# Size of the shared SBUF pool for 256-column activation tiles

A Trainium2 kernel in Tile, reviewed for correctness before it was run.

## The reference

~~~python
import jax, jax.numpy as jnp
from jax import lax
import numpy as np
import math
D_MODEL = 1024
BATCH = 1
SEQ = 256
DEPTH = 1
PLE_DIM = 256
D_CONF = D_MODEL // 2
D_SC = D_MODEL // 2
N_GROUPS_CONF = 8
N_GROUPS_SC = 8
CONF_KERNEL = 31
SC_KERNEL = 3
FFN_KERNEL = 3
D_FF = 2816
EPS = 1e-6
W_IN_COLS = 2 * D_CONF + 3 * D_SC + 2 * D_MODEL
def rmsnorm(x, g):
    xf = x.astype(jnp.float32)
    y = xf * lax.rsqrt(jnp.mean(xf * xf, axis=-1, keepdims=True) + EPS)
    return (y * g.astype(jnp.float32)).astype(x.dtype)
def layernorm(x, g, b):
    xf = x.astype(jnp.float32)
    mu = jnp.mean(xf, axis=-1, keepdims=True)
    var = jnp.mean(jnp.square(xf - mu), axis=-1, keepdims=True)
    y = (xf - mu) * lax.rsqrt(var + EPS)
    return (y * g.astype(jnp.float32) + b.astype(jnp.float32)).astype(x.dtype)
def causal_dwconv(u, w):
    k, c = w.shape
    return lax.conv_general_dilated(
        u, w[:, None, :].astype(u.dtype),
        window_strides=(1,), padding=[(k - 1, 0)],
        dimension_numbers=("NWC", "WIO", "NWC"),
        feature_group_count=c)
def first_inputs(seed: int = 0) -> dict:
    key = jax.random.key(seed)
    ks = jax.random.split(key, 24)
    f32 = jnp.float32
    def dense(k, shape, fan_in):
        return jax.random.normal(k, shape, f32) * (fan_in ** -0.5)
    def gain(k, shape):
        return 1.0 + 0.05 * jax.random.normal(k, shape, f32)
    def small(k, shape):
        return 0.02 * jax.random.normal(k, shape, f32)
    L = DEPTH
    return {
        "x": jax.random.normal(ks[0], (BATCH, SEQ, D_MODEL), f32),
        "p": jax.random.normal(ks[1], (DEPTH, BATCH, SEQ, PLE_DIM), f32),
        "g_mix": gain(ks[2], (L, D_MODEL)),
        "w_in": dense(ks[3], (L, D_MODEL, W_IN_COLS), D_MODEL),
        "b_gate": small(ks[4], (L, 2 * D_MODEL)),
        "conv_a_w": dense(ks[5], (L, CONF_KERNEL, D_CONF), CONF_KERNEL),
        "conv_a_b": small(ks[6], (L, D_CONF)),
        "ln_a_g": gain(ks[7], (L, D_CONF)),
        "ln_a_b": small(ks[8], (L, D_CONF)),
        "w_a_out": dense(ks[9], (L, D_CONF, D_MODEL), D_CONF),
        "conv_b_w": dense(ks[10], (L, SC_KERNEL, D_SC), SC_KERNEL),
        "w_b_out": dense(ks[11], (L, D_SC, D_MODEL), D_SC),
        "w_o": dense(ks[12], (L, D_MODEL, D_MODEL), D_MODEL),
        "g_ffn": gain(ks[13], (L, D_MODEL)),
        "w_up": dense(ks[14], (L, D_MODEL, 2 * D_FF), D_MODEL),
        "conv_f_w": dense(ks[15], (L, FFN_KERNEL, D_FF), FFN_KERNEL),
        "conv_f_b": small(ks[16], (L, D_FF)),
        "w_down": dense(ks[17], (L, D_FF, D_MODEL), D_FF),
        "g_ple": gain(ks[18], (L, D_MODEL)),
        "w_ple": dense(ks[19], (L, PLE_DIM, D_MODEL), PLE_DIM),
        "w_ple_gate": dense(ks[20], (L, D_MODEL, D_MODEL), D_MODEL),
        "g_final": gain(ks[21], (D_MODEL,)),
    }
def first_block(x, p, g_mix, w_in, b_gate, conv_a_w, conv_a_b, ln_a_g, ln_a_b, w_a_out,
              conv_b_w, w_b_out, w_o, g_ffn, w_up, conv_f_w, conv_f_b, w_down,
              g_ple, w_ple, w_ple_gate, g_final):
    o1 = D_CONF
    o2 = o1 + D_CONF
    o3 = o2 + D_SC
    o4 = o3 + D_SC
    o5 = o4 + D_SC
    o6 = o5 + D_MODEL
    for i in range(DEPTH):
        h = rmsnorm(x, g_mix[i])
        z = jnp.einsum("bsd,dn->bsn", h, w_in[i])
        a_val, a_gt = z[..., :o1], z[..., o1:o2]
        sc_b, sc_c, sc_v = z[..., o2:o3], z[..., o3:o4], z[..., o4:o5]
        gate_logits = z[..., o5:] + b_gate[i]
        g_a = jax.nn.sigmoid(gate_logits[..., :D_MODEL])
        g_b = jax.nn.sigmoid(gate_logits[..., D_MODEL:])
        a = a_val * jax.nn.sigmoid(a_gt)
        a = causal_dwconv(a, conv_a_w[i]) + conv_a_b[i]
        a = jax.nn.silu(layernorm(a, ln_a_g[i], ln_a_b[i]))
        y_a = jnp.einsum("bsc,cd->bsd", a, w_a_out[i])
        s = sc_b * causal_dwconv(sc_c * sc_v, conv_b_w[i])
        y_b = jnp.einsum("bsc,cd->bsd", s, w_b_out[i])
        x = x + jnp.einsum("bsd,de->bse", g_a * y_a + g_b * y_b, w_o[i])
        h = rmsnorm(x, g_ffn[i])
        u = jnp.einsum("bsd,df->bsf", h, w_up[i])
        f_gate = causal_dwconv(u[..., :D_FF], conv_f_w[i]) + conv_f_b[i]
        f = jax.nn.gelu(f_gate, approximate=True) * u[..., D_FF:]
        x = x + jnp.einsum("bsf,fd->bsd", f, w_down[i])
        pg = jax.nn.sigmoid(jnp.einsum("bsd,de->bse", rmsnorm(x, g_ple[i]), w_ple_gate[i]))
        x = x + pg * jnp.einsum("bsk,kd->bsd", p[i], w_ple[i])
    return rmsnorm(x, g_final)
HEAD_DIM = 64
SWA_Q_HEADS = 8
SWA_KV_HEADS = 2
SWA_GROUP = SWA_Q_HEADS // SWA_KV_HEADS
WINDOW = 128
DIFF_HEADS = 4
DIFF_V_DIM = 2 * HEAD_DIM
SWA_WIDTH = SWA_Q_HEADS * HEAD_DIM
DIFF_WIDTH = DIFF_HEADS * DIFF_V_DIM
MIX_WIDTH = SWA_WIDTH + DIFF_WIDTH
QA_COLS = SWA_Q_HEADS * HEAD_DIM
KA_COLS = SWA_KV_HEADS * HEAD_DIM
VA_COLS = SWA_KV_HEADS * HEAD_DIM
QB_COLS = DIFF_HEADS * 2 * HEAD_DIM
KB_COLS = DIFF_HEADS * 2 * HEAD_DIM
VB_COLS = DIFF_HEADS * DIFF_V_DIM
IN_COLS = QA_COLS + KA_COLS + VA_COLS + QB_COLS + KB_COLS + VB_COLS
IN_SPLITS = (QA_COLS, QA_COLS + KA_COLS, QA_COLS + KA_COLS + VA_COLS,
             QA_COLS + KA_COLS + VA_COLS + QB_COLS,
             QA_COLS + KA_COLS + VA_COLS + QB_COLS + KB_COLS)
Q_BLOCK = 128
D_FF_2 = 4 * D_MODEL
CONV_WIDTH = 3
def rms_norm(x, g):
    xf = x.astype(jnp.float32)
    xf = xf * lax.rsqrt(jnp.mean(xf * xf, axis=-1, keepdims=True) + EPS)
    return (xf * g.astype(jnp.float32)).astype(x.dtype)
def alibi_slopes(n):
    def pow2(m):
        start = 2.0 ** (-8.0 / m)
        return [start ** (i + 1) for i in range(m)]
    if math.log2(n).is_integer():
        s = pow2(n)
    else:
        c = 2 ** int(math.floor(math.log2(n)))
        s = pow2(c) + pow2(2 * c)[0::2][: n - c]
    return np.array(sorted(s, reverse=True), dtype=np.float32)
def swa_sink_attention(q, k, v, sinks, slopes):
    B, S = q.shape[0], q.shape[1]
    nb = S // WINDOW
    qb = q.reshape(B, nb, WINDOW, SWA_KV_HEADS, SWA_GROUP, HEAD_DIM)
    kb = k.reshape(B, nb, WINDOW, SWA_KV_HEADS, HEAD_DIM)
    vb = v.reshape(B, nb, WINDOW, SWA_KV_HEADS, HEAD_DIM)
    pad = ((0, 0), (1, 0), (0, 0), (0, 0), (0, 0))
    kk = jnp.concatenate([jnp.pad(kb, pad)[:, :-1], kb], axis=2)
    vv = jnp.concatenate([jnp.pad(vb, pad)[:, :-1], vb], axis=2)
    scores = jnp.einsum("bnqhgd,bnkhd->bnhgqk", qb, kk).astype(jnp.float32)
    scores = scores * (HEAD_DIM ** -0.5)
    qpos = jnp.arange(WINDOW)[:, None] + WINDOW
    kpos = jnp.arange(2 * WINDOW)[None, :]
    dist = qpos - kpos
    valid = (dist >= 0) & (dist < WINDOW)
    abs_k = jnp.arange(nb)[:, None, None] * WINDOW + kpos[None] - WINDOW
    valid = valid[None] & (abs_k >= 0)
    sl = slopes.reshape(SWA_KV_HEADS, SWA_GROUP)[:, :, None, None]
    scores = scores - sl * dist.astype(jnp.float32)[None, None]
    scores = jnp.where(valid[None, :, None, None], scores, -jnp.inf)
    sink = jnp.broadcast_to(
        sinks.astype(jnp.float32).reshape(1, 1, SWA_KV_HEADS, SWA_GROUP, 1, 1),
        scores.shape[:-1] + (1,))
    p = jax.nn.softmax(jnp.concatenate([scores, sink], axis=-1), axis=-1)[..., :-1]
    out = jnp.einsum("bnhgqk,bnkhd->bnqhgd", p.astype(v.dtype), vv)
    return out.reshape(B, S, SWA_Q_HEADS * HEAD_DIM)
def diff_attention(q, k, v, lam, slopes, subln_g, lambda_init):
    B, S = q.shape[0], q.shape[1]
    nb = S // Q_BLOCK
    qb = q.reshape(B, nb, Q_BLOCK, DIFF_HEADS, 2, HEAD_DIM).transpose(1, 0, 2, 3, 4, 5)
    kpos = jnp.arange(S)
    def block(args):
        q_blk, i = args
        s = jnp.einsum("bqhmd,bkhmd->bhmqk", q_blk, k).astype(jnp.float32)
        s = s * (HEAD_DIM ** -0.5)
        dist = (i * Q_BLOCK + jnp.arange(Q_BLOCK))[:, None] - kpos[None, :]
        s = s - slopes[None, :, None, None, None] * dist.astype(jnp.float32)
        s = jnp.where(dist >= 0, s, -jnp.inf)
        p = jax.nn.softmax(s, axis=-1)
        p_diff = p[:, :, 0] - lam * p[:, :, 1]
        return jnp.einsum("bhqk,bkhe->bqhe", p_diff.astype(v.dtype), v)
    out = lax.map(block, (qb, jnp.arange(nb)))
    out = out.transpose(1, 0, 2, 3, 4).reshape(B, S, DIFF_HEADS, DIFF_V_DIM)
    out = rms_norm(out, subln_g) * (1.0 - lambda_init)
    return out.reshape(B, S, DIFF_HEADS * DIFF_V_DIM)
def conv_ffn(h, w_up, conv_w, conv_b, w_down):
    u = jnp.einsum("bsd,df->bsf", h, w_up)
    up = jnp.pad(u, ((0, 0), (CONV_WIDTH - 1, 0), (0, 0)))
    S = u.shape[1]
    c = (conv_w[0] * up[:, 0:S] + conv_w[1] * up[:, 1:S + 1]
         + conv_w[2] * up[:, 2:S + 2] + conv_b)
    g, val = jnp.split(c, 2, axis=-1)
    return jnp.einsum("bsf,fd->bsd", jax.nn.gelu(g, approximate=True) * val, w_down)
def second_inputs(seed: int = 0) -> dict:
    key = jax.random.key(seed)
    ks = jax.random.split(key, 18)
    f32 = jnp.float32
    def nrm(k, shape, scale):
        return jax.random.normal(k, shape, f32) * scale
    def gain(k, shape):
        return 1.0 + 0.05 * jax.random.normal(k, shape, f32)
    return {
        "x": nrm(ks[0], (BATCH, SEQ, D_MODEL), 1.0),
        "attn_pre_g": gain(ks[1], (DEPTH, D_MODEL)),
        "w_in": nrm(ks[2], (DEPTH, D_MODEL, IN_COLS), D_MODEL ** -0.5),
        "swa_sinks": nrm(ks[3], (DEPTH, SWA_Q_HEADS), 0.5),
        "swa_out_g": gain(ks[4], (DEPTH, SWA_WIDTH)),
        "diff_lq1": nrm(ks[5], (DEPTH, HEAD_DIM), 0.1),
        "diff_lk1": nrm(ks[6], (DEPTH, HEAD_DIM), 0.1),
        "diff_lq2": nrm(ks[7], (DEPTH, HEAD_DIM), 0.1),
        "diff_lk2": nrm(ks[8], (DEPTH, HEAD_DIM), 0.1),
        "diff_subln_g": gain(ks[9], (DEPTH, DIFF_V_DIM)),
        "w_out": nrm(ks[10], (DEPTH, MIX_WIDTH, D_MODEL), MIX_WIDTH ** -0.5),
        "attn_post_g": gain(ks[11], (DEPTH, D_MODEL)),
        "ffn_pre_g": gain(ks[12], (DEPTH, D_MODEL)),
        "w_up": nrm(ks[13], (DEPTH, D_MODEL, 2 * D_FF_2), D_MODEL ** -0.5),
        "conv_w": nrm(ks[14], (DEPTH, CONV_WIDTH, 2 * D_FF_2), CONV_WIDTH ** -0.5),
        "conv_b": nrm(ks[15], (DEPTH, 2 * D_FF_2), 0.02),
        "w_down": nrm(ks[16], (DEPTH, D_FF_2, D_MODEL), D_FF_2 ** -0.5),
        "ffn_post_g": gain(ks[17], (DEPTH, D_MODEL)),
    }
def second_block(x, attn_pre_g, w_in, swa_sinks, swa_out_g, diff_lq1, diff_lk1, diff_lq2,
              diff_lk2, diff_subln_g, w_out, attn_post_g, ffn_pre_g, w_up, conv_w, conv_b,
              w_down, ffn_post_g):
    B, S = x.shape[0], x.shape[1]
    slopes = jnp.asarray(alibi_slopes(SWA_Q_HEADS + DIFF_HEADS))
    swa_slopes = slopes[:SWA_Q_HEADS]
    diff_slopes = slopes[SWA_Q_HEADS:]
    for layer in range(DEPTH):
        lambda_init = 0.8 - 0.6 * math.exp(-0.3 * layer)
        h = rms_norm(x, attn_pre_g[layer])
        proj = jnp.einsum("bsd,de->bse", h, w_in[layer])
        q_a, k_a, v_a, q_b, k_b, v_b = jnp.split(proj, IN_SPLITS, axis=-1)
        y_a = swa_sink_attention(
            q_a.reshape(B, S, SWA_Q_HEADS, HEAD_DIM),
            k_a.reshape(B, S, SWA_KV_HEADS, HEAD_DIM),
            v_a.reshape(B, S, SWA_KV_HEADS, HEAD_DIM),
            swa_sinks[layer], swa_slopes)
        y_a = rms_norm(y_a, swa_out_g[layer])
        lam = (jnp.exp(jnp.sum(diff_lq1[layer].astype(jnp.float32) * diff_lk1[layer].astype(jnp.float32)))
               - jnp.exp(jnp.sum(diff_lq2[layer].astype(jnp.float32) * diff_lk2[layer].astype(jnp.float32)))
               + lambda_init)
        y_b = diff_attention(
            q_b.reshape(B, S, DIFF_HEADS, 2, HEAD_DIM),
            k_b.reshape(B, S, DIFF_HEADS, 2, HEAD_DIM),
            v_b.reshape(B, S, DIFF_HEADS, DIFF_V_DIM),
            lam, diff_slopes, diff_subln_g[layer], lambda_init)
        mix = jnp.concatenate([y_a, y_b], axis=-1)
        x = x + rms_norm(jnp.einsum("bse,ed->bsd", mix, w_out[layer]), attn_post_g[layer])
        h2 = rms_norm(x, ffn_pre_g[layer])
        f = conv_ffn(h2, w_up[layer], conv_w[layer], conv_b[layer], w_down[layer])
        x = x + rms_norm(f, ffn_post_g[layer])
    return x
def setup_inputs(seed=0):
    out = dict(first_inputs(seed))
    for name, value in second_inputs(seed + 1).items():
        if name != "x":
            out[name + "_2"] = value
    return out
def reference(
    x, p, g_mix, w_in, b_gate, conv_a_w, conv_a_b, ln_a_g, ln_a_b, w_a_out, conv_b_w, w_b_out,
    w_o, g_ffn, w_up, conv_f_w, conv_f_b, w_down, g_ple, w_ple, w_ple_gate, g_final,
    attn_pre_g_2, w_in_2, swa_sinks_2, swa_out_g_2, diff_lq1_2, diff_lk1_2, diff_lq2_2,
    diff_lk2_2, diff_subln_g_2, w_out_2, attn_post_g_2, ffn_pre_g_2, w_up_2, conv_w_2, conv_b_2,
    w_down_2, ffn_post_g_2,
):
    x = first_block(
        x, p, g_mix, w_in, b_gate, conv_a_w, conv_a_b, ln_a_g, ln_a_b, w_a_out, conv_b_w,
        w_b_out, w_o, g_ffn, w_up, conv_f_w, conv_f_b, w_down, g_ple, w_ple, w_ple_gate,
        g_final,
    )
    return second_block(
        x, attn_pre_g_2, w_in_2, swa_sinks_2, swa_out_g_2, diff_lq1_2, diff_lk1_2, diff_lq2_2,
        diff_lk2_2, diff_subln_g_2, w_out_2, attn_post_g_2, ffn_pre_g_2, w_up_2, conv_w_2,
        conv_b_2, w_down_2, ffn_post_g_2,
    )
_drawn_inputs = setup_inputs
def setup_inputs(seed=0):
    import zlib
    import numpy as np
    out = dict(_drawn_inputs(seed))
    spreads = {}
    factors = {'b_gate': 8.0,
     'ln_a_b': 4.768,
     'conv_f_b': 4.076,
     'g_ple': 5.335,
     'diff_lq1_2': 6.161,
     'diff_lk1_2': 5.218,
     'conv_b_2': 3.421,
     'diff_lq2_2': 64.0,
     'diff_lk2_2': 64.0}
    for name, (base, spread) in spreads.items():
        noise = np.random.default_rng([zlib.crc32(name.encode()), seed]).standard_normal(out[name].shape)
        drawn = base * np.exp(spread * noise) if base else spread * noise
        out[name] = __import__('jax').numpy.asarray(drawn.astype(out[name].dtype))
    for name, factor in factors.items():
        out[name] = (out[name] * factor).astype(out[name].dtype)
    return out
~~~

## The kernel before

This version passed the check below.

Parts that the change does not touch are left out, as marked.

~~~python
import heapq
import math
from contextlib import ExitStack
import numpy as np
import concourse.bass as bass
import concourse.tile as tile
from concourse import mybir
from concourse._compat import with_exitstack
from concourse.masks import make_identity
F32 = mybir.dt.float32
F32R = mybir.dt.float32r
AF = mybir.ActivationFunctionType
ALU = mybir.AluOpType
AX = mybir.AxisListType
P = 128
T = 256
DM = 1024
EPS = 1e-6
NEG = -1.0e37
LAMBDA_INIT = 0.8 - 0.6 * math.exp(0.0)
GROUP = 8
def _alibi(n):
# ... lines 23 to 31 left out
SLOPES = _alibi(12)
QA_PERM = [h * 64 + d for c in range(4) for h in (c, c + 4) for d in range(64)]
# ... lines 34 to 74 left out
ORDER = _order()
# ... lines 76 to 83 left out
        if key[0] == "v":
            sizes = [5]
        for b in blocks:
            cur.append(b)
            if len(cur) == (sizes[0] if sizes else GROUP):
                groups.append(cur)
                cur = []
                if sizes:
                    sizes.pop(0)
    return groups
GROUPS = _groups()
NBLK = sum(len(g) for g in GROUPS)
VECS = [
    ("g_mix", 8), ("b_gate", 16), ("conv_a_w", 4 * 31), ("conv_a_b", 4), ("ln_a_g", 4),
    ("ln_a_b", 4), ("conv_b_w", 3 * 4), ("g_ffn", 8), ("conv_f_w", 3 * 22), ("conv_f_b", 22),
    ("g_ple", 8), ("g_final", 8), ("attn_pre_g_2", 8), ("swa_out_g_2", 4),
    ("diff_subln_g_2", 1), ("attn_post_g_2", 8), ("ffn_pre_g_2", 8), ("conv_w_2", 3 * 64),
    ("conv_b_2", 64), ("ffn_post_g_2", 8), ("swa_sinks_2", 8),
    ("diff_lq1_2", 64), ("diff_lk1_2", 64), ("diff_lq2_2", 64), ("diff_lk2_2", 64),
]
VOFF = {}
_o = 0
for _n, _w in VECS:
    VOFF[_n] = _o
    _o += _w
NV = _o
def _dist():
    q = np.arange(P)[:, None]
    k = np.arange(P)[None, :]
    diag = np.where(q >= k, q - k, -NEG).astype(np.float32)
    prev = (q + P - k).astype(np.float32)
    prev_w = np.where(q + P - k < 128, prev, -NEG).astype(np.float32)
    return np.ascontiguousarray(
        np.stack([np.concatenate([diag, prev_w, diag], 1), np.concatenate([diag, prev, diag], 1)], 1)
    )
ACT_SETS = (AF.Sigmoid, AF.Silu, AF.Gelu_apprx_tanh, AF.Exp)
class Plan:
    def __init__(self):
        self.clock = dict.fromkeys(("pe", "dve", "act", "pool", "dma"), 0.0)
        self.written, self.read = {}, {}
        self.now, self.heap, self.waiting, self.n, self.busy = 0.0, [], [], 0, False
        self.fill = {"dve": [], "act": []}
        self.table, self.by = None, {}
    def at(self, tiles):
        return max([self.written.get(t.tensor.name, 0.0) for t in tiles], default=0.0)
    def op(self, eng, cost, outs, ins):
        names = [t.tensor.name for t in outs]
        start = max(self.clock[eng], self.at(ins) + (0.08 if eng == "pe" else 0.0))
        for n in names:
            start = max(start, self.read.get(n, 0.0))
            if eng != "pe" and self.by.get(n) != eng:
                start = max(start, self.written.get(n, 0.0))
        end = start + cost
        self.clock[eng] = end
        lat = {"pe": 0.2, "dma": 1.9}.get(eng, 0.13)
        for n in names:
            self.written[n] = end + lat
            self.by[n] = eng
        for t in ins:
            self.read[t.tensor.name] = max(self.read.get(t.tensor.name, 0.0), end)
        if eng == "pe":
            self.now = max(self.now, end)
        return end
    def spawn(self, gen):
        try:
            y = next(gen)
        except StopIteration:
            return
        if callable(y):
            self.waiting.append((y, gen))
        elif isinstance(y, str):
            self.fill[y].append(gen)
        else:
            self.n += 1
            at = self.now + y if isinstance(y, (int, float)) else self.at(y) - 0.15
            heapq.heappush(self.heap, (at, self.n, gen))
    def _ready(self):
        moved = True
        while moved:
            moved = False
            for i, (c, g) in enumerate(self.waiting):
                if c():
                    del self.waiting[i]
                    self.spawn(g)
                    moved = True
                    break
    def _idle(self, limit):
        for e, gens in self.fill.items():
            if gens and self.clock[e] < limit:
                return e
        return None
    def work(self, until=0.0):
        if self.busy:
            return
        self.busy = True
        self._ready()
        while True:
            limit = max(self.now, until)
            if self.heap and self.heap[0][0] <= limit:
                at, _, g = heapq.heappop(self.heap)
                self.now = max(self.now, at)
                self.spawn(g)
            else:
                e = self._idle(limit + 0.1)
                if e is None:
                    break
                self.now = max(self.now, min(until, self.clock[e]))
                self.spawn(self.fill[e].pop(0))
            self._ready()
        self.busy = False
    def until(self, cond):
        self.busy = True
        self._ready()
        while not cond():
            e = self._idle(self.heap[0][0] if self.heap else math.inf)
            if e is None:
                at, _, g = heapq.heappop(self.heap)
                self.now = max(self.now, at)
                self.spawn(g)
            else:
                self.now = max(self.now, self.clock[e])
                self.spawn(self.fill[e].pop(0))
            self._ready()
        self.busy = False
class Engine:
    def __init__(self, plan, name, eng):
        self.plan, self.name, self.eng = plan, name, eng
    def __getattr__(self, op):
        f = getattr(self.eng, op)
        def call(*args, **kw):
            r = f(*args, **kw)
            out = kw["out"] if "out" in kw else args[0]
            outs = [out] + [kw[k] for k in ("accum_out",) if k in kw]
            rest = list(args[0 if "out" in kw else 1 :]) + [kw[k] for k in kw if k not in ("out", "accum_out")]
            ins = [a for a in rest if hasattr(a, "tensor")]
            self.plan.op(self.name, self.cost(op, out, ins, args, kw), outs, ins)
            return r
        return call
    def cost(self, op, out, ins, args, kw):
        n = math.prod(out.shape[1:])
        p = sum(1 for a in ins if math.prod(a.shape[1:]) == 1)
        if self.name == "pe":
            if op == "transpose":
                return 0.107
            if ins[0].tensor.dtype == F32R:
                return 0.0025 + n / 2400
            return 0.215 if n < 3 else n / 600
        if self.name == "act":
            c = (0.053 if ins[0].tensor.name[:2] == "ps" else 0.095) + 0.00083 * n + 0.095 * p + (0.1 if "accum_out" in kw else 0.0)
            func = args[2] if op == "activation" else None
            if func in ACT_SETS and func != self.plan.table:
                self.plan.table = func
                c += 1.28
            return c
        if self.name == "pool":
            if kw.get("op") == ALU.pow:
                return 0.07 + 0.28 * n
            return 0.14 + 0.00213 * n
        if self.name == "dma":
            return 0.1 + 128 * 4 * n / 360e3
        if op == "tensor_reduce":
            n = math.prod(ins[0].shape[1:])
        if op == "reciprocal":
            return 0.07 + 0.0063 * n
        if op == "tensor_scalar" and ins[0].tensor.name[:2] != "ps":
            return 0.11 + 0.00053 * n
        return 0.067 + 0.00105 * n + (0.06 if op == "scalar_tensor_tensor" and p else 0.0)
@with_exitstack
def block_kernel(ctx: ExitStack, tc: tile.TileContext, w, xT, pT, vec, dist, gpost, out):
    nc = tc.nc
    plan = Plan()
    V, S, G, TE, D = (
        Engine(plan, n, e)
        for n, e in (
            ("dve", nc.vector), ("act", nc.scalar), ("pool", nc.gpsimd), ("pe", nc.tensor), ("dma", nc.sync)
        )
    )
    cpool = ctx.enter_context(tc.tile_pool(name="cpool", bufs=1))
    wpool = ctx.enter_context(tc.tile_pool(name="wpool", bufs=3))
    ap = ctx.enter_context(tc.tile_pool(name="ap", bufs=1))
    ps = ctx.enter_context(tc.tile_pool(name="ps", bufs=8, space=bass.MemoryType.PSUM))
    ctx.enter_context(tc.manual_schedule())
    uid = [0]
    def nm(s):
        uid[0] += 1
        return f"{s}{uid[0]}"
    class Bank:
        def __init__(self):
            self.t = ps.tile([P, 512], F32, tag="ps", name=nm("ps"))
            self.open = False
        def __getitem__(self, k):
            return self.t[k]
        def half(self, i):
            return self.t[:, i * T : (i + 1) * T]
        def pair(self):
            return self.t.rearrange("p (a t) -> p a t", a=2)
        def first(self):
            r = not self.open
            self.open = True
            return r
    NC = 79
    def cf():
        return ap.tile([P, T], F32, tag="c", name=nm("cf"), bufs=NC)
    def cr():
        return ap.tile([P, T], F32R, tag="c", name=nm("cr"), bufs=NC)
    def pair():
        return ap.tile([P, 2, T], F32, tag="pair", name=nm("pair"), bufs=10)
    def small(n, tag="small", bufs=12):
        return ap.tile([P, n], F32, tag=tag, name=nm(tag), bufs=bufs)
    raw, split = {}, {}
    offs = [0]
    for g in GROUPS:
        offs.append(offs[-1] + len(g))
    nload, nsplit, pos = [0], [0], [0, 0]
    LEAD, HL = 4, 6
    pool_lo = [0]
    def ring(tag, i, bufs, dtype):
        t = wpool.tile([P, GROUP * P], dtype, tag=tag, name=f"{tag}{i}", bufs=bufs)
        names[tag, i] = t.tensor.name
        old = names.pop((tag, i - bufs), None)
        plan.read[t.tensor.name] = plan.read.get(old, 0.0)
        return t
    names = {}
    EARLY, LAST2 = 4, 4
    WARMA, WARMB = 8, 14
    POOL_LO, PL1, PL2, LIVE = 8, 0, 0, 4
    def load_to(g):
        while nload[0] <= min(g, len(GROUPS) - 1):
            i = nload[0]
            n = len(GROUPS[i])
            t = ring("raw", i, 4, F32)
            src = w[offs[i] * P * P : offs[i + 1] * P * P].rearrange("(p f) -> p f", p=P)
            D.dma_start(out=t[:, : n * P], in_=src)
            raw[i] = t
            nload[0] += 1
    def split_task(i):
        n = len(GROUPS[i]) * P
        t = raw.pop(i)
        yield [t]
        hi = ring("hi", i, HL, F32R)
        S.copy(hi[:, :n], t[:, :n])
        yield [hi]
        lo = ring("lo", i, HL, F32R)
        e = G if pool_lo[0] and i % 8 < pool_lo[0] else V
        e.tensor_tensor(lo[:, :n], t[:, :n], hi[:, :n].bitcast(F32), op=ALU.subtract)
        split[i] = (hi, lo)
        if i >= 4:
            load_to(i + 4)
    def split_to(g):
        while nsplit[0] <= min(g, len(GROUPS) - 1):
            load_to(nsplit[0])
            plan.spawn(split_task(nsplit[0]))
            nsplit[0] += 1
    def block(b, n=1):
        g, i = pos
        if i == 0:
            split_to(g + LEAD)
            if g not in split:
                plan.until(lambda: g in split)
        assert GROUPS[g][i] == b, (GROUPS[g][i], b)
        hi, lo = split[g]
        r = (hi[:, i * P : (i + n) * P], lo[:, i * P : (i + n) * P])
        i += n
        if i == len(GROUPS[g]):
            split.pop(g)
            g, i = g + 1, 0
        pos[0], pos[1] = g, i
        return r
    def mmul(o, lhsT, rhs, first, last, cost=None):
        TE.matmul(o, lhsT=lhsT, rhs=rhs, start=first, stop=last, skip_group_check=True)
    def run(key, dst, xs, lastk, hook=None):
        for n, b in enumerate(ORDER[key]):
            _, k, m = b
            if hook:
                hook(n, k)
            if xs[k] is None:
                plan.until(lambda: xs[k] is not None)
            wh, wl = block(b)
            xh, xl = xs[k]
            plan.work(plan.at((wh, wl, xh, xl)))
            bank, i = dst[m]
            o = bank.half(i)
            mmul(o, wh, xh, bank.first(), False)
            mmul(o, wh, xl, False, False)
            mmul(o, wl, xh, False, k == lastk)
    vt = cpool.tile([P, NV], F32, name="vt")
    gm = cpool.tile([P, 8], F32, name="gm")
    x = [cf() for _ in range(8)]
    D.dma_start(out=gm, in_=vec[:, VOFF["g_mix"] : VOFF["g_mix"] + 8])
    D.dma_start(out=x[0], in_=xT[0])
    load_to(2)
    D.dma_start(out=x[1], in_=xT[1])
    load_to(3)
    ident = cpool.tile([P, P], F32, name="ident")
    make_identity(nc, ident)
    ones = cpool.tile([P, P], F32, name="ones")
    G.memset(ones, 1.0)
    ones512 = cpool.tile([P, P], F32, name="ones512")
    G.memset(ones512, 1.0 / 512)
    means = {}
    for d in (1024, 512, 128):
        m = cpool.tile([P, 1], F32, name=f"mean{d}")
        G.memset(m, 1.0 / d)
        means[d] = m
    mh = cpool.tile([P, 8], F32, name="mh")
    G.memset(mh, -0.5)
    dt = cpool.tile([P, 2, 3 * P], F32, name="dt")
    def preload(func):
        S.activation(small(1, "pre", 1), mh[:, :1], func)
    pt = [None, None]
    def vec1(name, i):
        return vt[:, VOFF[name] + i : VOFF[name] + i + 1]
    def split_task2(src, store, i):
        hi, lo = cr(), cr()
        S.copy(hi, src)
        yield [hi]
        V.tensor_tensor(lo, src, hi.bitcast(F32), op=ALU.subtract)
        store[i] = hi, lo
    def lo_scaled(src, hi, scale, store, i, s=None):
        yield [hi]
        lo = cr()
        V.scalar_tensor_tensor(lo, src, scale, hi.bitcast(F32), op0=ALU.mult, op1=ALU.subtract)
        store[i] = hi, lo
        if s is not None:
            plan.spawn(s.later(src))
    class Sum:
        def __init__(self, n, eng=None):
            self.acc, self.left, self.eng = None, n, eng or G
        def add(self, t):
            if self.acc is None:
                self.acc = t
            else:
                n = cf()
                self.eng.tensor_tensor(n, self.acc, t, op=ALU.add)
                self.acc = n
            self.left -= 1
        def square(self, src, **kw):
            t = cf()
            S.activation(t, src, AF.Square, **kw)
            self.add(t)
        def later(self, src, **kw):
            yield "act"
            self.square(src, **kw)
        def done(self):
            return self.left == 0
        def mean(self, q, d, col=0):
            for h in range(2):
                TE.matmul(
                    q[:, col + h : col + h + 1], lhsT=self.acc[:, h * P : (h + 1) * P], rhs=means[d],
                    start=True, stop=True,
                )
    def rstd(src, n, add=None):
        v = small(n)
        V.tensor_scalar(v, src, EPS, None, op0=ALU.add)
        r = small(n)
        G.tensor_tensor(r, v, mh[:, :n], op=ALU.pow)
        return r
    def spread_mm(q, r2):
        for h in range(2):
            TE.matmul(
                q[:, h * P : (h + 1) * P], lhsT=r2[:, h : h + 1].to_broadcast([P, P]), rhs=ident,
                start=True, stop=True,
            )
    def norm_task(s, d, box, keep=True):
        yield s.done
        yield [s.acc]
        q = Bank()
        s.mean(q, d)
        yield [q.t]
        r = rstd(q[:, :2], 2)
        yield [r]
        spread_mm(q[:, T:], r)
        if keep:
            yield [q.t]
            o = cf()
            S.copy(o, q[:, T:])
            box[0] = o
        else:
            box[0] = q[:, T:]
    def bc2(r):
        return r.unsqueeze(1).to_broadcast([P, 2, T])
    def evac_pair(q, r):
        u = pair()
        V.tensor_tensor(u, q.pair(), bc2(r), op=ALU.mult)
        return u
    s1, r1 = Sum(8), [None]
    xs = [None] * 8
    def take_x(c):
        hi, lo = cr(), cr()
        S.activation(hi, x[c], AF.Identity, scale=gm[:, c : c + 1])
        yield [hi]
        V.scalar_tensor_tensor(lo, x[c], gm[:, c : c + 1], hi.bitcast(F32), op0=ALU.mult, op1=ALU.subtract)
        xs[c] = (hi, lo)
        yield "act"
        s1.square(x[c])
    plan.spawn(norm_task(s1, DM, r1))
    xn = [None] * 8
    def xn_task():
        yield lambda: r1[0] is not None
        yield [r1[0]]
        ts, hs = [], []
# ... lines 485 to 768 left out
    gsq = ap.tile([P, 8, 2], F32, tag="gsq", name="gsq", bufs=1)
# ... lines 770 to 858 left out
    def sc_tile(tag, bufs):
        return ap.tile([P, 3 * P], F32, tag=tag, name=nm(tag), bufs=bufs)
# ... lines 861 to 931 left out
    def swa_task():
# ... lines 933 to 938 left out
        for g in range(2):
            pts = []
            for b in range(3):
# ... lines 942 to 945 left out
                t = ap.tile([P, 512], F32, tag="pT", name=nm("pT"), bufs=4)
# ... lines 947 to 962 left out
        for b in range(2):
            yield [yo[b].t]
            sq = ap.tile([P, 512], F32, tag="pT", name=nm("pT"), bufs=4)
# ... lines 966 to 1011 left out
    for tt in range(2):
        vv.append(cpool.tile([P, 640], F32, name=f"vv{tt}"))
# ... lines 1014 to 1110 left out
    for p in range(4):
        sq = ap.tile([P, 512], F32, tag="pT", name=nm("pT"), bufs=4)
# ... lines 1113 to 1204 left out
    def last_task(tt):
        sm = small(2)
        ogs = [pair().rearrange("p a t -> p (a t)") for i in range(2)]
        for i in range(2):
            yield lambda: ended[1 + tt] > i
            t = ap.tile([P, 512], F32, tag="pT", name=nm("pT"), bufs=4)
# ... lines 1211 to 1221 left out
        for i in range(2):
            t = ap.tile([P, 512], F32, tag="pT", name=nm("pT"), bufs=4)
# ... lines 1224 to 1289 left out
def kernel(**inputs):
# ... lines 1291 to 1294 left out
    args = [
        nc.dram_tensor(f"{k}_in", list(v.shape), mybir.dt.from_np(v.dtype), kind="ExternalInput").ap()
        for k, v in arrays.items()
    ]
    out = nc.dram_tensor("out_0", [T, DM], F32, kind="ExternalOutput").ap()
# ... lines 1300 to 1305 left out
~~~

## The change

The kernel runs both blocks with activations laid out as 128 features by 256 tokens. Every fp32 activation from `cf()` and every float32r half from `cr()` takes a slot of one shared tag, "c", in pool `ap`. The change sets the number of slots to 40 in place of 79. This lowers the tag's SBUF footprint from 79 KiB to 40 KiB per partition, while the instruction stream and the arithmetic stay the same.

~~~diff
--- before.py
+++ after.py
@@ -280,9 +280,9 @@
         def first(self):
             r = not self.open
             self.open = True
             return r
-    NC = 79
+    NC = 40
     def cf():
         return ap.tile([P, T], F32, tag="c", name=nm("cf"), bufs=NC)
     def cr():
         return ap.tile([P, T], F32R, tag="c", name=nm("cr"), bufs=NC)
~~~

## The check

The check is the build for the chip, then a run in the instruction-level simulator with its race detector on. The run must end, and the outputs must be finite and agree with the reference within bounds. The ways it can end:

A. it passes
B. a data race: two accesses to the same memory (SBUF, PSUM or DRAM) that nothing orders, a PSUM bank conflict among them
C. a semaphore race: a wait that different increments can meet, or an increment or clear that is not ordered with a wait and can change what the wait sees
D. deadlock or hang: instructions wait on each other for ever, whether the build finds the cycle, the simulator stops, or the run times out
E. NaN or inf turns up in an output or on the way
F. wrong values: finite, but they differ from the reference by more than the check allows
G. a read of memory that was never written or still holds another tile's data, or an access out of bounds
H. the build refuses the kernel: no space, an operand or instruction that the hardware rules do not allow, or a check of the builder such as low-precision accumulation
I. the chip stops the program with an error

## The review, before the run

**What changes.** `NC` is read only by `cf()` and `cr()` in the shown code, as `bufs=NC` for tag "c". Both make tiles of 256 four-byte elements, so a slot is 1 KiB per partition. `Plan` never consults `NC`. Its order comes from modelled clocks, `plan.until` and `plan.work`, so the emitted order is the one that passed with 79 slots. `tc.manual_schedule()` should keep that order, so the scheduler is not expected to move a last reader ahead of a blocked allocation. The question is whether the peak of simultaneously live "c" tiles is at most 40.

**Live tiles at the start of block one.**
- `x = [cf() for _ in range(8)]` holds 8 tiles. The residual add needs them until `w_o` is evacuated.
- `take_x` makes `hi, lo = cr(), cr()` for each of eight chunks, which is 16 more. `run` reads all eight pairs for each output chunk, so none is free until the last product over `xs`. Running total: 24.
- `s1` adds a square and a running sum, and `norm_task` with `keep=True` adds `o = cf()`. Running total: about 25 to 27.
- `xn_task` waits for `r1[0]` and builds a normalised set. Its lists `ts, hs` and the array `xn` suggest hi and lo for eight chunks, 16 more. If any sweep over `xs` is emitted after it, the count is 8 + 16 + 16 + 1 = 41, already over.

**Live tiles later in block one.** The input projection has 36 output chunks (4 + 4 + 12 + 16). Before its operands can go, some mix of these is alive: the conformer branch as hi/lo (8), the short-convolution branch as hi/lo (8), and up to 16 gate chunks. Computing gates last gives 8 + 16 + 8 + 8 = 40 before `r1`, a temporary or one mixed output. Computing gates first keeps up to 16 sigmoid results; `pair()` has only 10 buffers and is used elsewhere.

**Other phases.**
- Attention: 8 residual, 16 projection operands and 13 q/k chunks make 37 unsplit, or 50 if split.
- First FFN: `f` has 22 chunks, so 44 hi/lo tiles if up finishes before down. Interleaving would avoid that, but the code is not shown.

**Consequence.** A 41st tile needs a slot whose releasing reader stands later in the emitted order. That reader sits behind the blocked writer on its engine, or depends on it through the PE, so the wait closes a cycle. Tile assigns slots at first write and finds this at build.

**Checked and safe.**
- Space: the tag shrinks by 39 KiB per partition and nothing else grows.
- Races and stale reads: Tile derives slot releases from all accessors, so a reused slot waits for its last reader. Fewer slots add waits, and each reused slot still has its own.
- Semaphores: no hand-written increments or waits appear in the shown code.
- PSUM: `ps` still has 8 banks, and `first()` still sets the start flag once per bank. The Trainium skill's page "PSUM — Partial Sum Buffer" says a `first_mm` clears the whole bank in the written quadrants, so one start for both halves is right.
- Weight rings: raw has 4 slots and hi/lo have 6 each, against `LEAD = 4`; unchanged.
- Dtypes: F32 and F32R tiles already shared the tag at equal size.
- Numerics: the same operations in the same order, so values and finiteness cannot move if the build completes.

**Least trust.** `NC = 40` against `x`, `xs`, `xn` and the branch tiles deserves the least trust. A peak of 40 or less would save it. The omitted lines could show that, but residual plus split operands already take 24, leaving 16 slots for everything else.

Chances: A 9%, B 1%, C 1%, D 84%, E 0.5%, F 1%, G 1%, H 2%, I 0.5%.

Forecast: D

## The result

The version deadlocked.

~~~text
DeadlockException: Deadlock detected!
Tile cf102_998 (needed by I-999, InstActivation from kernel.py::214) is waiting for a slot of tag 'c' of pool 'ap' (bufs=40); all of that tag's slots are held by cf100_921, cf1_71, cf2_72, cf3_73, cf4_74, cf5_75, cf66_501, cf67_503, cf6_76, cf7_77, cf80_593, cf81_595, cf82_597, cf83_599, cf88_674, cf89_676, cf8_78, cf90_689, cf91_691, cf93_758, cf94_760, cf96_837, cf97_839, cf99_919, cr50_424, cr52_436, cr53_438, cr55_448, cr56_450, cr58_460, cr59_462, cr61_474, cr62_476, cr64_490, cr65_492, cr74_522, cr75_524, cr77_534, cr78_536, cr79_544.
Tile raw30_1025 (needed by I-1026, InstDMACopy from kernel.py::214) is waiting for a slot of tag 'raw' of pool 'wpool' (bufs=4); all of that tag's slots are held by raw26_876, raw27_908, raw28_946, raw29_979.
If the tiles on a line above must be live at the same time, raise bufs= for their tag or give some of them another tag.
  line 1300, in kernel: with tile.TileContext(nc) as tc:
~~~

## Why

**The fault.** The one changed line is `NC = 40`. It is the `bufs=` of tag "c" in both `cf()` and `cr()`, so plain and float32r activations together share 40 slots. The emitted program needs a 41st tile while 40 are still held.

**The count.** The message lists 40 holders, in three groups.
- `cf1_71` to `cf8_78` are 8 tiles. `nm` counts from 1, and `x = [cf() for _ in range(8)]` is the first call that reaches it, so these are the residual tiles. The reference adds the residual only after `w_o`. The kernel lines for that are left out.
- 16 are `cr` tiles, from `cr50_424` to `cr79_544`. `take_x` draws a pair in one line, `hi, lo = cr(), cr()`, which gives consecutive numbers. `cr50` has no `cr` neighbour among the holders, and `cr77`, `cr78` and `cr79` make a run of three, so the 16 are not simply its eight pairs. They look like another hi/lo set, made partly as in `lo_scaled`, where the low half is allocated later.
- 16 are other `cf` tiles, from `cf66_501` to `cf100_921`.

The sum is 8 + 16 + 16 = 40, and `cf102_998` is the 41st.

**Order.** The waiter is the first write of `cf102_998`, instruction I-999. All holders were allocated before it: their suffixes run from 71 to 921, and the waiter's tile has 998. A slot returns only after every accessor of its tile. The accessors still outstanding therefore stand after I-999 in code order, or are themselves blocked. For `x`, the residual read is one that must come late. I-999 waits for a slot, and the accesses that would release one wait behind I-999, directly or through data. The order on each engine is taken to be fixed by `tc.manual_schedule()`, in which case no later work on the same engine can be moved forward.

**The second line.** `raw30_1025` waits for a `raw` slot held by `raw26` to `raw29`. In `split_task(26)` the copy and the subtraction that read `raw26` come first, and `load_to(i + 4)` then emits the load of group 30. `split_to` can also emit a load, and the message does not say which call did. Either way this line is a consequence. The `raw` ring has 4 slots in both versions, and `Plan` never reads `NC`, so the same stream passed with that ring. Its readers are stuck behind the "c" wait.

**The phase.** `w_in` has 4608 columns, so 36 × 8 = 288 blocks, or at least 36 groups of up to 8. If its blocks lead `ORDER`, which is left out, group 30 lies inside the projection, where its operands are still needed.

**Repair.** None is shown. The smallest supported one is to put back `NC = 79`. The version with that line passed, so 79 slots are enough for this order. A value from 41 to 78 is not run. `NC = 41` would give `cf102_998` its slot, but the message does not show the later peak. More `raw` buffers alone would leave the "c" wait in place (not run).

**Not settled.**
- What the 16 `cf` tiles and `cf102` hold.
- Which later instruction would release the first slot.
- The true peak.

The place `kernel.py::214` is printed for both an activation and a DMA copy. This fits the common call in `Engine`, so it does not name a site.

## On a chip

The build stops with the exception, so no program reaches a chip. If such a cycle of waits were emitted, it would hang: the Trainium skill's page "Debugging Trainium Hangs" names an unsatisfiable set of dependencies or semaphore waits as a cause of kernel hangs.

## The review in hindsight

The forecast was right. The step that decided it was "A 41st tile needs a slot whose releasing reader stands later in the emitted order", together with the observation that `Plan` never consults `NC`. That made the peak of live tiles the main question.

The weaker part is the mix behind the number. The review counted "8 + 16 + 16 + 1 = 41", taking the `xs` pairs and the `xn` pairs as live together. It also offered "8 + 16 + 8 + 8 = 40", with both branches as hi/lo. Either mix would put 32 `cr` tiles among the holders. The message has only 16, with 16 plain `cf` tiles beside them.

Another mix of the review, the residual, one operand set and "up to 16 sigmoid results", agrees with the split by type, but the message does not say that those `cf` tiles are gates. The review hedged the first sum with an "if", and the lines that would fix the mix are left out.

Listing the weight ring as unchanged was correct. The `raw` line in the message is a consequence and no second fault.

## What to carry to other kernels

When a change lowers `bufs=` of a tag that several helpers share, count every tile of every helper that is alive at the same time, starting with long-lived ones such as a residual. If the program order is fixed and the planner that made it does not know the slot count, one tile too many can be enough to close a cycle. In a deadlock message with several lines, sort the holders by kind and name, and check which tag's `bufs` the change touched. A tag that worked unchanged in the passing version is more likely to be waiting on the other one.
